# Vector-engine order of work within each step of the decode-attention and HGRN2 mix stage

A Trainium2 kernel in raw Bass, reviewed for correctness before it was run.

## The reference

~~~python
import jax, jax.numpy as jnp
from jax import lax
import numpy as np
D_MODEL = 1024
BATCH = 1
SEQ = 1024
DEPTH = 2
DEC_BATCH = 8
DEC_SEQ = 8
PAST_LEN = 8192
PAGE_SIZE = 128
N_EVEN = (DEPTH + 1) // 2
N_ODD = DEPTH // 2
HG_HEADS = 4
HG_KDIM = 128
HG_VDIM = D_MODEL // 2 // HG_HEADS
HG_QDIM = HG_HEADS * HG_KDIM
HG_WIDTH = HG_HEADS * HG_VDIM
MLA_HEADS = 4
QK_NOPE = 128
QK_ROPE = 64
V_HEAD = 128
Q_LORA = 384
KV_LORA = 256
LAT_DIM = KV_LORA + QK_ROPE
MLA_WIDTH = MLA_HEADS * V_HEAD
MLA_SCALE = (QK_NOPE + QK_ROPE) ** -0.5
ROPE_THETA = 10000.0
Q_BLOCK = 128
NEG_BIG = -1e30
TINY = 1e-30
GLA_HEADS = 4
GLA_KEY = D_MODEL // 2
GLA_VAL = D_MODEL
GLA_HK = GLA_KEY // GLA_HEADS
GLA_HV = GLA_VAL // GLA_HEADS
GATE_RANK = 16
GATE_TAU = 16.0
D_FF = 4 * D_MODEL
CHUNK = 64
EPS = 1e-6
EVEN_SPLIT = [HG_QDIM, HG_QDIM, HG_WIDTH, HG_WIDTH, Q_LORA, KV_LORA, QK_ROPE]
EVEN_COLS = sum(EVEN_SPLIT)
ODD_SPLIT = [GLA_KEY, GLA_KEY, GLA_VAL, GLA_VAL, GATE_RANK]
ODD_COLS = sum(ODD_SPLIT)
kernel_name = 'hybrid_hgrn2_mla_gla_decode_step'
def _split(x, sizes):
    idx = np.cumsum(sizes)[:-1].tolist()
    return jnp.split(x, idx, axis=-1)
def rmsnorm(x, w):
    xf = x.astype(jnp.float32)
    y = xf * lax.rsqrt(jnp.mean(xf * xf, axis=-1, keepdims=True) + EPS)
    return (y * w.astype(jnp.float32)).astype(x.dtype)
def rope(x, pos):
    half = x.shape[-1] // 2
    inv = ROPE_THETA ** (-jnp.arange(half, dtype=jnp.float32) / half)
    ang = pos.astype(jnp.float32)[:, None] * inv[None, :]
    cos = jnp.cos(ang)[:, None, :]
    sin = jnp.sin(ang)[:, None, :]
    x1 = x[..., :half].astype(jnp.float32)
    x2 = x[..., half:].astype(jnp.float32)
    return jnp.concatenate([x1 * cos - x2 * sin, x1 * sin + x2 * cos], axis=-1).astype(x.dtype)
def gated_linear_scan(q, k, v, log_f, s0):
    B, T, H, K = q.shape
    V = v.shape[-1]
    L = min(CHUNK, T)
    n = -(-T // L)
    pad = n * L - T
    def blocks(a):
        a = jnp.pad(a.astype(jnp.float32), ((0, 0), (0, pad), (0, 0), (0, 0)))
        return a.reshape(B, n, L, H, a.shape[-1]).transpose(1, 0, 3, 2, 4)
    qc, kc, vc, gc = blocks(q), blocks(k), blocks(v), blocks(log_f)
    causal = jnp.tril(jnp.ones((L, L), dtype=bool))[:, :, None]
    def step(S, inp):
        qb, kb, vb, gb = inp
        b = jnp.cumsum(gb, axis=2)
        o_inter = jnp.einsum('bhtk,bhkv->bhtv', qb * jnp.exp(b), S)
        diff = b[:, :, :, None, :] - b[:, :, None, :, :]
        decay = jnp.where(causal, jnp.exp(jnp.minimum(diff, 0.0)), 0.0)
        scores = jnp.sum(qb[:, :, :, None, :] * decay * kb[:, :, None, :, :], axis=-1)
        o = o_inter + jnp.einsum('bhts,bhsv->bhtv', scores, vb)
        b_last = b[:, :, -1, :]
        k_dec = kb * jnp.exp(b_last[:, :, None, :] - b)
        S_new = jnp.exp(b_last)[..., None] * S + jnp.einsum('bhsk,bhsv->bhkv', k_dec, vb)
        return S_new, o
    S, o = lax.scan(step, s0.astype(jnp.float32), (qc, kc, vc, gc))
    o = o.transpose(1, 0, 3, 2, 4).reshape(B, n * L, H, V)[:, :T]
    return o.astype(v.dtype), S.astype(s0.dtype)
def hgrn2_mixer(q_raw, f_raw, i_raw, g_raw, lb, norm_w, s0):
    B, T, _ = q_raw.shape
    shp_k = (B, T, HG_HEADS, HG_KDIM)
    z = f_raw.reshape(shp_k).astype(jnp.float32)
    lbh = lb.reshape(HG_HEADS, HG_KDIM).astype(jnp.float32)
    f = lbh + (1.0 - lbh) * jax.nn.sigmoid(z)
    log_f = jnp.log(jnp.maximum(f, TINY))
    k = (1.0 - lbh) * jax.nn.sigmoid(-z)
    q = jax.nn.silu(q_raw.reshape(shp_k)) * (HG_KDIM ** -0.5)
    v = i_raw.reshape(B, T, HG_HEADS, HG_VDIM)
    o, s_new = gated_linear_scan(q, k, v, log_f, s0)
    o = rmsnorm(o, norm_w) * jax.nn.silu(g_raw.reshape(B, T, HG_HEADS, HG_VDIM))
    return o.reshape(B, T, HG_WIDTH), s_new
def mla_attend(q_lat, q_pe, lat, q_pos, k_pos):
    c_kv = lat[..., :KV_LORA]
    k_pe = lat[..., KV_LORA:]
    s = (jnp.einsum('bqhc,bkc->bhqk', q_lat, c_kv, preferred_element_type=jnp.float32)
         + jnp.einsum('bqhr,bkr->bhqk', q_pe, k_pe, preferred_element_type=jnp.float32)) * MLA_SCALE
    s = jnp.where(k_pos[None, :] <= q_pos[:, None], s, NEG_BIG)
    p = jax.nn.softmax(s, axis=-1)
    return jnp.einsum('bhqk,bkc->bqhc', p.astype(lat.dtype), c_kv)
def mla_mixer(c_q, c_kv_raw, k_r, pos, past_lat, q_norm_w, w_uq, kv_norm_w, w_uk, w_uv):
    B, T, _ = c_q.shape
    q = (rmsnorm(c_q, q_norm_w) @ w_uq).reshape(B, T, MLA_HEADS, QK_NOPE + QK_ROPE)
    q_nope = q[..., :QK_NOPE]
    q_pe = rope(q[..., QK_NOPE:], pos)
    c_kv = rmsnorm(c_kv_raw, kv_norm_w)
    k_pe = rope(k_r[:, :, None, :], pos)[:, :, 0, :]
    rows = jnp.concatenate([c_kv, k_pe], axis=-1)
    q_lat = jnp.einsum('bthn,hcn->bthc', q_nope, w_uk)
    if past_lat is None:
        blk = min(Q_BLOCK, T)
        nb = T // blk
        def blockwise(a):
            return a.reshape(B, nb, blk, *a.shape[2:]).swapaxes(0, 1)
        out = lax.map(lambda qs: mla_attend(qs[0], qs[1], rows, qs[2], pos),
                      (blockwise(q_lat), blockwise(q_pe), pos.reshape(nb, blk)))
        out = out.swapaxes(0, 1).reshape(B, T, MLA_HEADS, KV_LORA)
    else:
        lat = jnp.concatenate([past_lat, rows], axis=1)
        k_pos = jnp.arange(lat.shape[1])
        out = mla_attend(q_lat, q_pe, lat, pos, k_pos)
    o = jnp.einsum('bthc,hcv->bthv', out, w_uv)
    return o.reshape(B, T, MLA_WIDTH), rows
def even_mixer(h, pos, past_lat, s0, lb, w_in, hg_norm_w, q_norm_w, w_uq, kv_norm_w, w_uk, w_uv, w_out):
    hq, hf, hi, hg, cq, ckv, kr = _split(h @ w_in, EVEN_SPLIT)
    o_a, s_new = hgrn2_mixer(hq, hf, hi, hg, lb, hg_norm_w, s0)
    o_b, rows = mla_mixer(cq, ckv, kr, pos, past_lat, q_norm_w, w_uq, kv_norm_w, w_uk, w_uv)
    return jnp.concatenate([o_a, o_b], axis=-1) @ w_out, rows, s_new
def gla_mixer(h, s0, w_in, w_a2, b_a, norm_w, w_out):
    B, T, _ = h.shape
    q, k, v, r, a1 = _split(h @ w_in, ODD_SPLIT)
    log_a = jax.nn.log_sigmoid((a1 @ w_a2 + b_a).astype(jnp.float32)) / GATE_TAU
    shp_k = (B, T, GLA_HEADS, GLA_HK)
    o, s_new = gated_linear_scan(q.reshape(shp_k) * (GLA_HK ** -0.5), k.reshape(shp_k),
                                 v.reshape(B, T, GLA_HEADS, GLA_HV), log_a.reshape(shp_k), s0)
    o = rmsnorm(o, norm_w) * jax.nn.silu(r.reshape(B, T, GLA_HEADS, GLA_HV))
    return o.reshape(B, T, GLA_VAL) @ w_out, s_new
def sq_relu_mlp(h, w_up, w_down):
    a = jax.nn.relu(h @ w_up)
    return (a * a) @ w_down
def setup_inputs(seed: int = 0) -> dict:
    key = jax.random.key(seed)
    ks = jax.random.split(key, 25)
    f32 = jnp.float32
    def nrm(k, shape, scale):
        return jax.random.normal(k, shape, f32) * scale
    def gain(k, shape):
        return 1.0 + 0.02 * jax.random.normal(k, shape, f32)
    n_pages = PAST_LEN // PAGE_SIZE
    n_used = DEC_BATCH * n_pages
    n_phys = -(-n_used * 5 // 4)
    page_table = jax.random.permutation(ks[5], n_phys)[:n_used].reshape(DEC_BATCH, n_pages).astype(jnp.int32)
    return {
        'x_prompt': nrm(ks[0], (BATCH, SEQ, D_MODEL), 1.0),
        'x_sample': nrm(ks[1], (DEC_BATCH, DEC_SEQ, D_MODEL), 1.0),
        'cache_mla': nrm(ks[2], (N_EVEN, n_phys, PAGE_SIZE, LAT_DIM), 1.0),
        'state_hgrn': nrm(ks[3], (N_EVEN, DEC_BATCH, HG_HEADS, HG_KDIM, HG_VDIM), 0.5),
        'state_gla': nrm(ks[4], (N_ODD, DEC_BATCH, GLA_HEADS, GLA_HK, GLA_HV), 0.5),
        'page_table': page_table,
        'norm_mix': gain(ks[6], (DEPTH, D_MODEL)),
        'norm_mlp': gain(ks[7], (DEPTH, D_MODEL)),
        'norm_final': gain(ks[8], (D_MODEL,)),
        'w_in_even': nrm(ks[9], (N_EVEN, D_MODEL, EVEN_COLS), D_MODEL ** -0.5),
        'lower_bounds': nrm(ks[10], (N_EVEN, HG_QDIM), 0.5),
        'hgrn_norm': gain(ks[11], (N_EVEN, HG_VDIM)),
        'q_norm': gain(ks[12], (N_EVEN, Q_LORA)),
        'w_uq': nrm(ks[13], (N_EVEN, Q_LORA, MLA_HEADS * (QK_NOPE + QK_ROPE)), Q_LORA ** -0.5),
        'kv_norm': gain(ks[14], (N_EVEN, KV_LORA)),
        'w_uk': nrm(ks[15], (N_EVEN, MLA_HEADS, KV_LORA, QK_NOPE), QK_NOPE ** -0.5),
        'w_uv': nrm(ks[16], (N_EVEN, MLA_HEADS, KV_LORA, V_HEAD), KV_LORA ** -0.5),
        'w_out_even': nrm(ks[17], (N_EVEN, HG_WIDTH + MLA_WIDTH, D_MODEL), (HG_WIDTH + MLA_WIDTH) ** -0.5),
        'w_in_odd': nrm(ks[18], (N_ODD, D_MODEL, ODD_COLS), D_MODEL ** -0.5),
        'w_alpha2': nrm(ks[19], (N_ODD, GATE_RANK, GLA_KEY), GATE_RANK ** -0.5),
        'b_alpha': nrm(ks[20], (N_ODD, GLA_KEY), 0.01),
        'gla_norm': gain(ks[21], (N_ODD, GLA_HV)),
        'w_out_odd': nrm(ks[22], (N_ODD, GLA_VAL, D_MODEL), GLA_VAL ** -0.5),
        'w_up': nrm(ks[23], (DEPTH, D_MODEL, D_FF), D_MODEL ** -0.5),
        'w_down': nrm(ks[24], (DEPTH, D_FF, D_MODEL), D_FF ** -0.5),
    }
def reference(x_prompt, x_sample, cache_mla, state_hgrn, state_gla, page_table, norm_mix, norm_mlp,
              norm_final, w_in_even, lower_bounds, hgrn_norm, q_norm, w_uq, kv_norm, w_uk, w_uv,
              w_out_even, w_in_odd, w_alpha2, b_alpha, gla_norm, w_out_odd, w_up, w_down):
    B, T, _ = x_prompt.shape
    Bd, Td, _ = x_sample.shape
    n_pages = page_table.shape[1]
    past_len = n_pages * PAGE_SIZE
    pos_p = jnp.arange(T)
    pos_s = past_len + jnp.arange(Td)
    p_lb = jax.nn.softmax(lower_bounds.astype(jnp.float32), axis=0)
    lbs = jnp.cumsum(p_lb, axis=0) - p_lb[0]
    zero_hg = jnp.zeros((B, HG_HEADS, HG_KDIM, HG_VDIM), x_prompt.dtype)
    zero_gla = jnp.zeros((B, GLA_HEADS, GLA_HK, GLA_HV), x_prompt.dtype)
    xp, xs = x_prompt, x_sample
    mla_p, mla_s, hg_p, hg_s, gla_p, gla_s = [], [], [], [], [], []
    for layer in range(DEPTH):
        hp = rmsnorm(xp, norm_mix[layer])
        hs = rmsnorm(xs, norm_mix[layer])
        if layer % 2 == 0:
            e = layer // 2
            past = cache_mla[e][page_table].reshape(Bd, past_len, LAT_DIM)
            wts = (lbs[e], w_in_even[e], hgrn_norm[e], q_norm[e], w_uq[e], kv_norm[e],
                   w_uk[e], w_uv[e], w_out_even[e])
            dp, rows_p, sp = even_mixer(hp, pos_p, None, zero_hg, *wts)
            ds, rows_s, ss = even_mixer(hs, pos_s, past, state_hgrn[e], *wts)
            mla_p.append(rows_p)
            mla_s.append(rows_s)
            hg_p.append(sp)
            hg_s.append(ss)
        else:
            o = layer // 2
            wts = (w_in_odd[o], w_alpha2[o], b_alpha[o], gla_norm[o], w_out_odd[o])
            dp, sp = gla_mixer(hp, zero_gla, *wts)
            ds, ss = gla_mixer(hs, state_gla[o], *wts)
            gla_p.append(sp)
            gla_s.append(ss)
        xp = xp + dp
        xs = xs + ds
        xp = xp + sq_relu_mlp(rmsnorm(xp, norm_mlp[layer]), w_up[layer], w_down[layer])
        xs = xs + sq_relu_mlp(rmsnorm(xs, norm_mlp[layer]), w_up[layer], w_down[layer])
    y_prompt = rmsnorm(xp, norm_final)
    y_sample = rmsnorm(xs, norm_final)
    return (y_prompt, y_sample, jnp.stack(mla_p), jnp.stack(mla_s), jnp.stack(hg_p),
            jnp.stack(hg_s), jnp.stack(gla_p), jnp.stack(gla_s))
_drawn_inputs = setup_inputs
def setup_inputs(seed=0):
    import zlib
    import numpy as np
    out = dict(_drawn_inputs(seed))
    spreads = {}
    factors = {'norm_final': 8.93,
     'hgrn_norm': 4.408,
     'q_norm': 8.0,
     'kv_norm': 3.267,
     'b_alpha': 8.0,
     'gla_norm': 27.215,
     'norm_mlp': 2.668}
    for name, (base, spread) in spreads.items():
        noise = np.random.default_rng([zlib.crc32(name.encode()), seed]).standard_normal(out[name].shape)
        drawn = base * np.exp(spread * noise) if base else spread * noise
        out[name] = __import__('jax').numpy.asarray(drawn.astype(out[name].dtype))
    for name, factor in factors.items():
        out[name] = (out[name] * factor).astype(out[name].dtype)
    return out
~~~

## The kernel before

This version passed the check below.

Parts that the change does not touch are left out, as marked.

~~~python
import math
from contextlib import ExitStack
import numpy as np
import concourse.bass as bass
from concourse import mybir
F32 = mybir.dt.float32
F32R = mybir.dt.float32r
I32 = mybir.dt.int32
ACT = mybir.ActivationFunctionType
ALU = mybir.AluOpType
AX = mybir.AxisListType
P = 128
D = 1024
KD = D // P
SEQ = 1024
NB, TS = 8, 8
NS = NB * TS
T = SEQ + NS
HEADS = 4
CHUNKS = [(0, 384), (384, 352), (736, 352)]
NC = len(CHUNKS)
FF = 4096
EVEN_COLS = 2752
ODD_COLS = 3088
Q_LORA, KV_LORA, ROPE = 384, 256, 64
LAT = KV_LORA + ROPE
PAGES = 64
SCALE = (128 + ROPE) ** -0.5
ROPE_THETA = 10000.0
NEG = -1e30
EPS = 1e-6
TINY = 1e-30
GATE_RANK, GATE_TAU = 16, 16.0
LEVELS = [1, 2, 4, 8, 16, 32, 64]
Z_Q, Z_F, Z_I, Z_G, Z_CQ, Z_CKV, Z_KR = 0, 512, 1024, 1536, 2048, 2432, 2688
G_Q, G_K, G_V, G_R, G_A = 0, 512, 1024, 2048, 3072
Z_ROWS = 3072
PRODUCTS = (1, 2, 6, 5, 7, 3, 4)
class Kit:
    pass
class Stage:
# ... lines 42 to 49 left out
    def sb(self, name, shape, dt=F32):
        return self.stack.enter_context(self.nc.sbuf_tensor(f"{self.name}_{name}", shape, dt))
# ... lines 52 to 55 left out
    def ps(self, name, shape, dt=F32):
        return self.stack.enter_context(self.nc.psum_tensor(f"{self.name}_{name}", shape, dt))
    def sem(self, name):
        self.sems.append(self.nc.alloc_semaphore(f"{self.name}_{name}"))
        return self.sems[-1]
    def carried(self, name):
        return self.nc.alloc_semaphore(f"{self.name}_{name}")
# ... lines 63 to 104 left out
def store_stage(nc, K):
    with Stage(nc, "store") as s:
# ... lines 107 to 115 left out
        TILES = 9
# ... lines 117 to 159 left out
class Norm:
    SUMS = [(0, 512), (512, 512), (1024, NS)]
    REST = KD - 1
# ... lines 163 to 246 left out
def first_two_groups(pe, bank, w, x_hi, x_lo, first, xhi_done, xlo_done, summed, norm):
    LAG = 3
    SUMS_AT, LAST_SUM_AT = (5, 7) if norm.own is None else (7, 7)
# ... lines 250 to 269 left out
def mlp_stage(nc, K, name, norm, w_up, w_down, following):
    PAIRS, HALF = FF // (2 * P), T // 2
    C = HALF // 2
    N = len(PRODUCTS)
    at = {p: n for n, p in enumerate(PRODUCTS)}
    BLOCKS, GROUPS = PAIRS // 2, KD // 2
    UNITS = BLOCKS * GROUPS
    PLAIN, CUTS = 2, 4
    B12 = 12
    PARTS = ("11", "21", "12", "22")
    PLAIN_STEPS = [(0, "11", 1), (1, "21", 1), (2, "11", 2), (3, "21", 2), (0, "12", B12), (1, "22", B12), (2, "12", 3), (3, "22", 3)]
    UP = [(m, PLAIN_STEPS[n]) for m in range(PLAIN) for n in range(8)]
    UP += [(m, p) for m in range(PLAIN, PAIRS) for p in PRODUCTS]
    FIRST = 8 * PLAIN
    STEPS_UP = len(UP)
    DOWN = [(v, p) for v in range(UNITS) for p in PRODUCTS]
    STEPS = STEPS_UP + len(DOWN)
    step_up = {s: i for i, s in enumerate(UP)}
    step_down = {s: STEPS_UP + i for i, s in enumerate(DOWN)}
    SLOTS_UP, SLOTS_DOWN = 4, 8
    STARTS = (1, 2, 5)
    HIGHS, LOWS = (1, 2, B12, 3, 5, 6, 7, 4), (1, 2, B12, 3, 5, 7, 6, 4)
    ON_DVE = [n for n in range(N) if n % 2 == 0]
    ON_POOL = [n for n in range(N) if n % 2]
    with Stage(nc, name) as s:
# ... lines 295 to 303 left out
        X = [s.ps(f"X{i}", [P, 2, 512]) for i in range(2)]
        Y, Z = s.ps("Y", [P, 2, 512]), s.ps("Z", [P, 2, 512])
# ... lines 306 to 387 left out
        FORM_OF = {1: "b11", 2: "b21", 3: "b22", 5: "t1", 6: "t2", 7: "b12", 4: "t1"}
# ... lines 389 to 392 left out
        FIRST_FORMS = {1: (0, 0), 2: (1, 0), 3: (1, 1), B12: (0, 1)}
# ... lines 394 to 913 left out
def even_stage(nc, K, M):
    GROUPS = [("q", i) for i in range(HEADS)] + [("cq", i) for i in range(3)] + [("ckv", i) for i in range(2)] + [("kr", 0)]
    GROUPS += [(kind, i) for kind in "fig" for i in range(HEADS)]
    N = len(GROUPS)
    BASE = dict(q=Z_Q, f=Z_F, i=Z_I, g=Z_G, cq=Z_CQ, ckv=Z_CKV, kr=Z_KR)
    at = {name: g for g, name in enumerate(GROUPS)}
    LATENT = range(at["cq", 0], at["kr", 0] + 1)
    STORED = [g for g in range(N) if g not in LATENT]
    SUM_Q, SUM_KV = at["ckv", 0], at["f", 0]
    FORM_Q, FORM_KV = at["ckv", 1], at["f", 1]
    def column(g):
        return BASE[GROUPS[g][0]] + GROUPS[g][1] * P
    with Stage(nc, "even") as s:
# ... lines 927 to 952 left out
        LATENTS = dict(q=(0, 3, Q_LORA, norm_q), kv=(3, 2, KV_LORA, norm_kv))
# ... lines 954 to 1136 left out
def latent_stage(nc, K, M):
    RB = 8
# ... lines 1139 to 1150 left out
    USES = banks_in_order()
# ... lines 1152 to 1375 left out
def prompt_attention_stage(nc, K, M):
    TILES = [(h, qt) for h in range(HEADS) for qt in (range(8) if h % 2 == 0 else range(7, -1, -1))]
    N = len(TILES)
    HALF = 512
    SUM_AT = 6
# ... lines 1381 to 1384 left out
    with Stage(nc, "pattn") as s:
# ... lines 1386 to 1390 left out
        S = [s.ps(f"S{i}", [P, SEQ]) for i in range(2)]
        PT = s.ps("PT", [P, 8, P])
        O = [s.ps(f"O{i}", [P, 512]) for i in range(2)]
# ... lines 1394 to 1564 left out
def even_mix_stage(nc, K, M, following):
    Q = HEADS * TS
    GR, BL = 4, 4
    STEPS = NB * PAGES // (GR * BL)
    PER = STEPS // NB
    GROUPS = STEPS * GR
    RING = 12
    KT = 4
    DVE_UNITS = (1, 3)
# ... lines 1574 to 1577 left out
    FORMS = (0, 1, 2, 2, 3, 4)
    ROWF = BL * LAT
    place = [(n % 2) * 2 + n // 2 for n in range(BL)]
    C = SEQ // P
    L, LS, UC = len(LEVELS) + 1, 4, 4
    SLOTS = 2 * STEPS // HEADS
    LEAD = 4
    VALUES_AT = 5
    def first_level_at(h):
        return 3 if h else 6
    def banks_in_order():
        uses = [(("k", 0, u), "D" if u in DVE_UNITS else "A") for u in range(units(0))]
        def of_slot(slot):
            for h in range(HEADS):
                own = slot + LEAD - SLOTS * h
                if own == VALUES_AT:
                    uses.extend((("v", h, g), "A") for g in range(3))
# ... lines 1595 to 1612 left out
    USES = banks_in_order()
# ... lines 1614 to 1620 left out
    def sigmoids_at(step):
        return any(2 * step + LEAD - SLOTS * h == 14 for h in range(HEADS))
    with Stage(nc, "mix") as s:
        lat = s.sb("lat", [P, RING - M.AHEAD, ROWF])
# ... lines 1625 to 1648 left out
        KB = [s.ps(f"KB{i}", [P, 512]) for i in range(KT)]
        S, O, HB = s.ps("S", [P, 512]), s.ps("O", [P, 512]), s.ps("HB", [P, C, P])
# ... lines 1651 to 1707 left out
        def _(sp):
# ... lines 1709 to 1739 left out
            def slot(n):
                for h in range(HEADS):
                    own_slot = n + LEAD - SLOTS * h
                    if own_slot == 2 and h:
                        store_o(h - 1)
# ... lines 1745 to 1764 left out
            sp.wait_ge(table_in, 16)
            for n in range(-LEAD, 0):
                slot(n)
            for step in range(STEPS):
# ... lines 1769 to 1791 left out
        def _(pool):
# ... lines 1793 to 1826 left out
            def slot(n):
                for h in range(HEADS):
                    own_slot = n + LEAD - SLOTS * h
                    if own_slot == -1 and h:
                        prepare_q(h)
# ... lines 1832 to 1842 left out
            fetch(2)
            for n in range(-2 - LEAD, 0):
                slot(n)
            for step in range(STEPS):
# ... lines 1847 to 1852 left out
        def _(pe):
# ... lines 1854 to 1897 left out
            def value(step):
# ... lines 1899 to 1903 left out
                for h in range(HEADS):
                    if 2 * (step + 1) == SLOTS * h + 16 - LEAD:
                        pe.wait_ge(h_o_out, h + 1)
                    if h and 2 * (step + 1) == SLOTS * h + 4 - LEAD:
                        pe.wait_ge(a_out, L * h + 1)
                for r in range(BL):
# ... lines 1910 to 1922 left out
            def level(h, li):
# ... lines 1924 to 1936 left out
                if li < LS:
                    before = SLOTS * h - LEAD - 1 + (6 + li if li else first_level_at(h))
                    if before // 2:
                        pe.wait_ge(gathered, before // 2)
# ... lines 1941 to 1950 left out
            def head_values(h):
# ... lines 1952 to 1959 left out
                pe.wait_ge(s0_in, 16 * h + 16)
                pe.wait_ge(gathered, (SLOTS * h + 14 - LEAD) // 2)
                pe.matmul(o_sample, v_tok[0:NS, C, :], a[0:NS, C, 0:NS], start=True, stop=False)
                for bi in range(NB):
# ... lines 1964 to 1979 left out
            def slot(n):
                for h in range(HEADS):
                    own_slot = n + LEAD - SLOTS * h
                    if own_slot == first_level_at(h):
                        level(h, 0)
# ... lines 1985 to 2028 left out
        def _(act):
# ... lines 2030 to 2120 left out
            def slot(n):
                for h in range(HEADS):
                    own_slot = n + LEAD - SLOTS * h
                    if own_slot == 16:
                        head_out(h)
# ... lines 2126 to 2139 left out
                for h in range(HEADS):
                    own_slot = n + LEAD - SLOTS * h
                    if own_slot == 17:
                        mean_logs(h)
# ... lines 2144 to 2148 left out
            def after_copies(n):
                for h in range(1, HEADS):
                    if n + LEAD - SLOTS * h == -2:
                        sigmoids(h)
            shift(2, 0, 2, 0)
# ... lines 2154 to 2159 left out
            for u in act_units(0):
                copy_keys(0, u)
            for n in range(-2 - LEAD, -LEAD):
                slot(n)
            for b in range(NB):
                act.wait_ge(nm_made, 1)
                act.activation(pn[:, b, :], sn[:, b, :], ACT.Exp, bias=nm_new[:, b:b + 1], scale=SCALE,
                               accum_out=den_new[:, b:b + 1]).then_inc(pn_made, 1)
            for n in range(-LEAD, 0):
                slot(n)
            for step in range(STEPS):
# ... lines 2171 to 2188 left out
        def _(dve):
# ... lines 2190 to 2216 left out
                                         op0=ALU.mult, op1=ALU.add)
                dve.scalar_tensor_tensor(out=acc[:, b, :], in0=acc[:, b, :], scalar=alpha[:, col], in1=O[:, 0:KV_LORA],
                                         op0=ALU.mult, op1=ALU.add).then_inc(gathered, 1)
            def mix_gate(h):
                dve.wait_ge(f_sig, h)
                dve.tensor_scalar(logf, logf, lb[:, 4, h:h + 1], lb[:, 3, h:h + 1], ALU.mult, ALU.add).then_inc(f_mixed, 1)
                dve.wait_ge(f_mixed, h)
                dve.tensor_scalar(logf, logf, TINY, None, ALU.max).then_inc(f_clamped, 1)
                dve.wait_ge(k_sig, h)
                dve.tensor_scalar(hk, hk, lb[:, 4, h:h + 1], None, ALU.mult).then_inc(k_ready, 1)
            def running_sum(h):
                dve.wait_ge(logged, h)
                dve.tensor_scalar(logf, logf, 0.0, None, ALU.min).then_inc(clamped, 1)
                dve.wait_ge(clamped, h)
                dve.wait_ge(diffed, 7 * h)
                dve.wait_ge(expb_out, h)
                dve.tensor_tensor_scan(hb, starts[:], logf, 0.0, ALU.mult, ALU.add).then_inc(b_made, 1)
            def to_chunk_end(h):
                if h:
                    dve.wait_ge(b_made, h)
                    dve.wait_ge(q_silu, h)
                for t0, t1, w in ((0, SEQ, P), (SEQ, T, TS)):
                    bl = hb[:, t0:t1].rearrange("p (n m) -> p n m", m=w)
                    end = dve.tensor_tensor(soft[:, t0:t1].rearrange("p (n m) -> p n m", m=w),
                                            bl[:, :, w - 1:w].broadcast_to([P, (t1 - t0) // w, w]), bl, ALU.subtract)
                end.then_inc(k_diff, 1)
            def decayed_queries(h):
                dve.wait_ge(expb_out, h + 1)
                if h:
                    dve.wait_ge(q_ready, h)
                dve.tensor_copy(last_dec[:, 0:C], q_dec[:, P - 1:SEQ:P])
                dve.tensor_copy(last_dec[:, C:C + NB], q_dec[:, SEQ + TS - 1:T:TS]).then_inc(last_made, 1)
                dve.wait_ge(last_made, h + 1)
                dve.tensor_tensor(q_dec, hq, q_dec, ALU.mult).then_inc(q_dec_made, 1)
            def decayed_keys(h):
                dve.wait_ge(k_decay, h + 1)
                if h:
                    dve.wait_ge(k_ready, h)
                dve.tensor_tensor(soft, hk, soft, ALU.mult).then_inc(k_dec_made, 1)
            def scale(h, n):
                d, w, z = LEVELS[n], width(n), n % 2
                dve.wait_ge(decayed, 7 * h + n + 1)
                if n == 0 and h:
                    dve.wait_ge(gate_made, h)
                if n == 1 and h:
                    dve.wait_ge(ho_stored, 16 * h)
                if n >= 2:
                    dve.wait_ge(paired, L * h + n)
                dve.tensor_tensor(half(x[z][:, 0:w], d, False), half(dec[:, z, 0:w], d, False),
                                  half(hk[:, 0:w], d, False), ALU.mult)
                dve.tensor_tensor(half(x[z][:, 0:w], d, True), half(dec[:, z, 0:w], d, True),
                                  half(hq[:, 0:w], d, True), ALU.mult).then_inc(x_made, 1)
            def keep(h, li):
                dve.wait_ge(paired, L * h + li + 1)
                if li == 0:
                    if h:
                        dve.wait_ge(h_valued, 2 * h)
                    for g in range(2):
                        dve.copy_predicated(a[:, 4 * g:4 * g + 4, :], levels[:, 0:1, :].broadcast_to([P, 4, P]),
                                            HB[:, 4 * g:4 * g + 4, :])
                    dve.copy_predicated(a[0:NS, C, 0:NS], levels[0:NS, 0, 0:NS], pair[0]).then_inc(a_out, 1)
                    return
                d = LEVELS[li - 1]
                n = P // (2 * d)
                dve.wait_ge(a_out, L * h + li)
                end = dve.copy_predicated(
                    a[:, 0:C, :].rearrange("p c (n m) -> p c n m", m=2 * d)[:, :, :, d:2 * d],
                    half(levels[:, li, :], d, True).unsqueeze(1).broadcast_to([P, C, n, d]),
                    HB[:].rearrange("p c (n m) -> p c n m", m=2 * d)[:, :, :, d:2 * d])
                if li < LS:
                    end = dve.copy_predicated(half(a[0:NS, C, 0:NS], d, True), half(levels[0:NS, li, 0:NS], d, True),
                                              half(pair[li % 2], d, True))
                end.then_inc(a_out, 1)
            def states(h, n):
                dve.wait_ge(*filled(("U", h, n)))
                b = bank_of(("U", h, n))
                if n == 0 and h:
                    dve.wait_ge(state_stored, 16 * h)
                    dve.wait_ge(h_valued, 2 * h)
                for c in range(n * UC, n * UC + UC):
                    u = b[:, (c - n * UC) * P:(c - n * UC + 1) * P]
                    if c == 0:
                        end = dve.tensor_copy(state[:, 0, :], u)
                    else:
                        dve.wait_ge(s_made, C * h + c)
                        end = dve.scalar_tensor_tensor(out=state[:, c, :], in0=state[:, c - 1, :], scalar=last_dec[:, c:c + 1],
                                                       in1=u, op0=ALU.mult, op1=ALU.add)
                    end.then_inc(s_made, 1)
            def sample_states(h):
                dve.wait_ge(h_valued, 2 * h + 2)
                for j in range(2):
                    dve.wait_ge(*filled(("S", h, j)))
                    b = bank_of(("S", h, j))
                    for n in range(4):
                        bi = 4 * j + n
                        end = dve.scalar_tensor_tensor(out=s0[:, bi, :], in0=s0[:, bi, :],
                                                       scalar=last_dec[:, C + bi:C + bi + 1],
                                                       in1=b[:, n * P:(n + 1) * P], op0=ALU.mult, op1=ALU.add)
                    end.then_inc(us_out, 1)
            def normalise(h):
                dve.wait_ge(rstd_out, h + 1)
                dve.wait_ge(h_o_out, h + 1)
                dve.scalar_tensor_tensor(out=ho, in0=ho, scalar=w_norm[:, 0:1], in1=rstd, op0=ALU.mult, op1=ALU.mult
                                         ).then_inc(normed, 1)
            def apply_gate(h):
                dve.wait_ge(gate_made, h + 1)
                dve.wait_ge(normed, h + 1)
                dve.tensor_tensor(ho, ho, gate[:], ALU.mult).then_inc(final, 1)
            def slot(n):
                for h in range(HEADS):
                    own_slot = n + LEAD - SLOTS * h
                    if own_slot == -1 and h:
                        mix_gate(h)
                    if own_slot == 3 and h:
                        running_sum(h)
                    if own_slot == 4:
                        to_chunk_end(h)
                    if own_slot == 5:
                        decayed_queries(h)
                    if own_slot == 6:
                        decayed_keys(h)
                    if own_slot == (4 if h else 7):
                        keep(h, 0)
                    if 8 <= own_slot <= 14:
                        keep(h, own_slot - 7)
                    if 6 <= own_slot <= 12:
                        scale(h, own_slot - 6)
                    if own_slot == 18:
                        normalise(h)
                for h in range(HEADS):
                    if n + LEAD - SLOTS * h == 19:
                        apply_gate(h)
            def bank_slot(n):
                for h in range(HEADS):
                    own_slot = n + LEAD - SLOTS * h
                    if own_slot == 11:
                        states(h, 0)
                    if own_slot == 13:
                        states(h, 1)
                    if own_slot == 17:
                        sample_states(h)
            dve.memset(q[ROPE:P, 2, :, :], 0.0).then_inc(q_made, 1)
            for form in (3, 6):
                dve.memset(q[0:ROPE, form, :, :], 0.0).then_inc(q_made, 1)
            dve.tensor_copy(q[:, 0:2, :, :], M.qs[:, 0:2, :, :, :].rearrange("p c b h t -> p c b (h t)")).then_inc(q_made, 1)
            dve.tensor_tensor(fold[:], K.ident[:, 0:Q], K.ident[:, Q:2 * Q], ALU.add).then_inc(fold_made, 1)
            for n in (2, 3):
                dve.wait_ge(fold_made, n - 1)
                dve.tensor_tensor(fold[:], fold[:], K.ident[:, n * Q:(n + 1) * Q], ALU.add).then_inc(fold_made, 1)
            for u in DVE_UNITS:
                copy_keys(0, u)
            dve.wait_ge(mask_in, 16)
            dve.wait_ge(sn_made, 1)
            dve.tensor_tensor(sn, S[0:Q, :].rearrange("p (b t) -> p b t", b=NB), newmask, ALU.add).then_inc(sn_masked, 1)
            dve.wait_ge(sn_masked, 1)
            dve.tensor_reduce(m_new[:], sn, AX.X, ALU.max).then_inc(sn_topped, 1)
            dve.wait_ge(sn_topped, 1)
            dve.tensor_scalar(nm_new[:], m_new[:], -SCALE, None, ALU.mult).then_inc(nm_made, 1)
            dve.wait_ge(cleared, 1)
            dve.wait_ge(h_norm, 16)
            dve.wait_ge(h_const, 16)
            for n in range(-2 - LEAD, -LEAD):
                slot(n)
            for n in range(-LEAD, 0):
                slot(n)
            for step in range(STEPS):
                later = step + 1 < STEPS
                slot(2 * step)
                maxima(step)
                if later:
                    copy_keys(step + 1, 1)
                if step:
                    gather(step - 1)
                if later:
                    copy_keys(step + 1, 3)
                slot(2 * step + 1)
                bank_slot(2 * step + 1)
            gather(STEPS - 1)
def odd_stage(nc, K, G, following):
    GROUPS = [("R", 0), ("R", 1), ("A", 0), ("R", 2), ("R", 3), ("R", 4)]
    for h in range(HEADS):
        GROUPS += [("Q", h), ("K", h), ("V", h)]
    GROUPS += [("V", i) for i in range(HEADS, 2 * HEADS)] + [("R", i) for i in range(5, 2 * HEADS)]
    N = len(GROUPS)
    BASE = dict(Q=G_Q, K=G_K, V=G_V, R=G_R, A=G_A)
    at = {name: g for g, name in enumerate(GROUPS)}
    GATE = at["A", 0]
    LOGITS_AFTER = GATE + 1
    GATE_COLS, QUARTERS = 32, 4
    ZB, DB = 6, 4
    FORMS = len(LEVELS) + 2
    K_DEC, Q_DEC = len(LEVELS), len(LEVELS) + 1
    LS = 4
    BEFORE_STORES = GATE + 3
    def column(g):
        kind, i = GROUPS[g]
        return BASE[kind] + i * P
    def place(g):
        return g - (1 if g > GATE else 0)
    def forms_at(g, c):
        for h in range(HEADS):
            n = 3 * (g - at["V", h]) + c
            if 0 <= n < FORMS:
                return [(h, n)]
        return []
    def forms_of(g):
        return [f for c in range(NC) for f in forms_at(g, c)]
    def gates_at(g, c):
        n = 3 * (g - at["Q", 0]) + c - 1
        return [n] if 0 <= n < HEADS else []
    def width(n):
        return T if n + 1 < LS or n >= K_DEC else SEQ
    with Stage(nc, "odd") as s:
        x_hi, x_lo = s.sb("x_hi", [P, KD, T], F32R), s.sb("x_lo", [P, KD, T], F32R)
        raw = [K.first[:].rearrange("p (k n) -> p k n", n=P), s.sb("raw", [P, KD, P])[:]]
        w_hi, w_lo = s.sb("w_hi", [P, 2, KD, P], F32R), s.sb("w_lo", [P, 2, KD, P], F32R)
        bank = [[s.ps(f"bank{i}{c}", [P, 512]) for c in range(NC)] for i in range(2)]
        zout, norm = s.sb("zout", [P, ZB, T]), Norm(s, K, G.f[:, 0, :])
        b = G.f[:, DB:DB + HEADS, :]
        w2, bias = s.sb("w2", [P, HEADS * P]), s.sb("bias", [P, HEADS])
        w_gate = s.sb("w_gate", [P, KD, GATE_COLS])
        last_dec, starts = G.last_dec, G.starts
        rstd, a1 = norm.rstd, K.acc
        forms = [G.f[:, i, :] for i in range(DB)]
        logits = norm.psum
        high, low = split_x(K, 2, x_hi, x_lo)
        raw_in = [s.sem("raw_in0"), s.sem("raw_in1")]
        hi_done, lo_done = s.sem("hi_done"), s.sem("lo_done")
        summed, evacuated = s.sem("summed"), s.sem("evacuated")
        xhi_done, xlo_done = s.sem("xhi_done"), s.sem("xlo_done")
        z_out = G.z_out = [s.carried(f"z_out{i}") for i in range(ZB)]
        G.z_stored = [16 * len([g for g in range(N) if g != GATE and place(g) % ZB == i]) for i in range(ZB)]
        G.v_stored = [(z_out[place(at["V", i]) % ZB], 16 * (place(at["V", i]) // ZB + 1)) for i in range(2)]
        gate_in, starts_in, logit_made, biased = (s.sem(n) for n in ("gate_in", "starts_in", "logit_made", "biased"))
        abs_out, sig_out, soft_out, log_sig, clamped, b_made = (s.sem(n) for n in (
            "abs_out", "sig_out", "soft_out", "log_sig", "clamped", "b_made"))
        diffed, decayed, form_made, last_made, scan_in = (s.sem(n) for n in (
            "diffed", "decayed", "form_made", "last_made", "scan_in"))
        form_out = [s.sem(f"form_out{i}") for i in range(DB)]
        following_in, cleared = s.sem("following_in"), s.sem("cleared")
        first = FirstWeights(s, K.first, *(v[:, 0].rearrange("p k n -> p (k n)") for v in (w_hi, w_lo)), hi_done, lo_done)
        block = s.block()
        wv = K.w_in_odd[0].rearrange("(k p) n -> p k n", p=P)
        def half(ap, m, second):
            return ap.rearrange("p (n m) -> p n m", m=2 * m)[:, :, m:2 * m] if second else \
                ap.rearrange("p (n m) -> p n m", m=2 * m)[:, :, 0:m]
        def form(h, n):
            return forms[(FORMS * h + n) % DB]
        def form_free(eng, h, n):
            e = FORMS * h + n
            if e >= DB:
                eng.wait_ge(form_out[e % DB], 16 * (e // DB))
            else:
                eng.wait_ge(b_made, HEADS)
        @block.sync
        def _(sp):
            def load(g):
                i = g % 2
                w = GATE_RANK if g == GATE else P
                sp.dma_start(raw[i][:, :, 0:w], wv[:, :, column(g):column(g) + w]).then_inc(raw_in[i], 16)
            def store(g):
                if g == GATE:
                    return
                i = place(g) % ZB
                sp.wait_ge(evacuated, 3 * g + 9)
                sp.dma_start(K.z[column(g):column(g) + P, :], zout[:, i, :]).then_inc(z_out[i], 16)
            def store_form(h, n):
                e = FORMS * h + n
                sp.wait_ge(form_made, e + 1)
                sp.dma_start(K.forms[h, n, :, 0:width(n)], form(h, n)[:, 0:width(n)]).then_inc(form_out[e % DB], 16)
            def load_scan():
                for i in range(DB):
                    sp.wait_ge(form_out[i], 16 * len(range(i, FORMS * HEADS, DB)))
                for kind in "KQ":
                    n = place(at[kind, 0])
                    sp.wait_ge(z_out[n % ZB], 16 * (n // ZB + 1))
                for n in range(G.FB):
                    src = K.z[column(at["KQ"[n], 0]):column(at["KQ"[n], 0]) + P, :] if n < 2 else \
                        K.forms[0, n - 2, :, 0:width(n - 2)]
                    sp.dma_start(G.f[:, n, 0:src.shape[-1]], src).then_inc(scan_in, 16)
                sp.dma_start(G.levels, K.c_levels).then_inc(scan_in, 16)
            load(1)
            sp.dma_start(K.x_save, K.xT[:]).then_inc(scan_in, 16)
            sp.dma_start(G.own[:], K.c_own).then_inc(scan_in, 16)
            sp.wait_ge(cleared, 2)
            for j in range(QUARTERS):
                sp.dma_start(w2[j * GATE_COLS:j * GATE_COLS + GATE_RANK, :], K.w_alpha2[0]).then_inc(gate_in, 16)
            with nc.allow_non_contiguous_dma(reason="a column of b_alpha for each head, once"):
                sp.dma_start(bias[:], K.b_alpha[0].rearrange("(h p) -> p h", p=P)).then_inc(gate_in, 16)
            sp.dma_start(starts[:], K.c_starts).then_inc(starts_in, 16)
            for g in range(2, BEFORE_STORES):
# ... lines 2508 to 2580 left out
        def _(dve):
# ... lines 2582 to 2622 left out
            def scale(h, n):
# ... lines 2624 to 2630 left out
                if n == Q_DEC:
                    C = SEQ // P
# ... lines 2633 to 2729 left out
def gla_stage(nc, K, G):
    VC = 2
    V = VC * P
    C = SEQ // P
    L, LS = len(LEVELS) + 1, 4
    ITEMS, FB, RB = L + 1, G.FB, 5
    QW = 32
    K_DEC, Q_DEC = len(LEVELS), len(LEVELS) + 1
    UC = 512 // V
    SLOTS = L
# ... lines 2740 to 2751 left out
    def banks_in_order():
        uses = []
        for p in range(HEADS + 1):
            for i in range(SLOTS):
                if p and i == sample_slot(p):
                    uses.append((("oq", p - 1, 0), "A"))
# ... lines 2758 to 2771 left out
    USES = banks_in_order()
# ... lines 2773 to 2778 left out
    with Stage(nc, "gla") as s:
# ... lines 2780 to 2790 left out
        HB, PB = s.ps("HB", [P, C, P]), s.ps("PB", [P, 512])
# ... lines 2792 to 2828 left out
        def _(sp):
# ... lines 2830 to 2870 left out
            for p in range(HEADS + 1):
                for i in range(SLOTS):
                    if p < HEADS:
                        if i == 0:
# ... lines 2875 to 2886 left out
        def _(pool):
# ... lines 2888 to 2914 left out
            for p in range(HEADS + 1):
                for i in range(SLOTS):
                    if 0 < p < HEADS and i == 5:
                        sum_squares(p - 1)
                    if p < HEADS and i == min(slot_of("v", p) + 1, SLOTS - 1):
                        own_values(p)
                    if p and i == update_slot(p) + (2 if p < HEADS else 0):
# ... lines 2922 to 2929 left out
        def _(pe):
# ... lines 2931 to 3026 left out
            for p in range(HEADS + 1):
                for i in range(SLOTS):
                    if p and i == sample_slot(p):
                        sample_queries(p - 1)
# ... lines 3031 to 3048 left out
        def _(act):
# ... lines 3050 to 3108 left out
            for p in range(HEADS + 1):
                for i in range(SLOTS):
                    if p and i == sample_slot(p):
                        queries_out(p - 1)
# ... lines 3113 to 3125 left out
        def _(dve):
            def keep(h, li):
                dve.wait_ge(paired, L * h + li + 1)
                a_h = a[:, h % 2, :, :]
# ... lines 3130 to 3198 left out
            for p in range(HEADS + 1):
                for i in range(SLOTS):
                    if p < HEADS:
                        keep(p, i)
                    if state_groups(p, i):
                        states(p, state_groups(p, i))
# ... lines 3205 to 3211 left out
def even_out_stage(nc, K, M, following):
    N, GR = KD, 4
    Q = HEADS * TS
    SLOT = [0, 1, 2, 7, 3, 4, 5, 6]
    ORDER = [(0, 0), (0, 1), (0, 2), (1, 0), (1, 1), (1, 2)]
    def count(g, c):
        return ORDER.index((g, c)) + 1 if g < 2 else 3 * g + c + 1
    with Stage(nc, "evenout") as s:
# ... lines 3220 to 3229 left out
        A, B = s.ps("A", [P, 512]), s.ps("B", [P, 512])
# ... lines 3231 to 3441 left out
def odd_out_stage(nc, K, G, following):
    N, VC, LAST = KD, 2, 6
    V = VC * P
    with Stage(nc, "oddout") as s:
# ... lines 3446 to 3557 left out
        def _(pe):
# ... lines 3559 to 3567 left out
            LAG, MEANS_AT = 2, 1
# ... lines 3569 to 3597 left out
def first_mixers(nc, K, between, following):
    with ExitStack() as stack:
        M = Kit()
        def keep(on, name, shape, dt=F32):
            return on.enter_context(nc.sbuf_tensor(f"mla_{name}", shape, dt))
        M.wuv, M.rows_new = keep(stack, "wuv", [P, 2, HEADS, P]), keep(stack, "rows_new", [NS, LAT])
        M.ckv_new, M.kpe_new = keep(stack, "ckv_new", [P, 2, NS]), keep(stack, "kpe_new", [P, NS])
        M.qs = keep(stack, "qs", [P, 3, NB, HEADS, TS])
        M.AHEAD, M.COME, M.TWICE = 4, 3, tuple(step for step in range(NB * PAGES // 16) if step % 2 == 0 and step)
        M.HQ, M.LOGF, M.HK, M.HB, M.SIG = 0, 1, 2, 3, 6
        M.lb = keep(stack, "lb", [P, 5, HEADS])
        M.lat, M.index = keep(stack, "lat", [P, M.AHEAD, 4 * LAT]), keep(stack, "index", [P, NB * PAGES // 4], I32)
        with ExitStack() as prompt:
            M.diag = keep(prompt, "diag", [P, P])
            M.w_uq, M.wuk = keep(prompt, "w_uq", [P, 3, HEADS, 192]), keep(prompt, "wuk", [P, 2 * HEADS, P])
            M.cos, M.sin, M.rot = (keep(prompt, n, [P, w]) for n, w in (("cos", T), ("sin", T), ("rot", P)))
            even_stage(nc, K, M)
            M.ckv, M.kpe = K.xT[:, 3:5, :], K.xT[:, 5, :]
            M.rows, M.qn, M.qpe = (keep(prompt, n, w) for n, w in (
                ("rows", [P, 8, LAT]), ("qn", [P, HEADS, T]), ("qpe", [P, 2, T])))
            M.kn, M.v = keep(prompt, "kn", [P, HEADS, SEQ]), keep(prompt, "v", [P, 8, HEADS * P])
            latent_stage(nc, K, M)
            prompt_attention_stage(nc, K, M)
        Q, M.PER = HEADS * TS, PAGES // 16
        M.fold, M.acc = keep(stack, "fold", [P, Q]), keep(stack, "acc", [P, NB, KV_LORA])
        M.m, M.den = keep(stack, "m", [P, NB * M.PER]), keep(stack, "den", [P, NB * M.PER])
        M.pn, M.m_new, M.den_new = keep(stack, "pn", [Q, NB, NS]), keep(stack, "m_new", [Q, NB]), keep(stack, "den_new", [Q, NB])
        even_mix_stage(nc, K, M, between)
        even_out_stage(nc, K, M, following)
def second_mixer(nc, K, between, following):
    with ExitStack() as stack:
        G = Kit()
        def keep(name, shape, dt=F32):
            return stack.enter_context(nc.sbuf_tensor(f"gla_{name}", shape, dt))
        G.FB = 8
        G.f, G.starts = keep("f", [P, G.FB, T]), keep("starts", [P, T])
        G.last_dec, G.own = keep("last_dec", [P, HEADS, SEQ // P + NB]), keep("own", [NS, NB])
        L = len(LEVELS) + 1
        G.levels = G.starts[:, 0:L * P].bitcast(I32).rearrange("p (l t) -> p l t", l=L)
        G.w_norm, G.rstd = keep("w_norm", [P, 2]), keep("rstd", [P, T])
        G.last_gate, G.last_sq, G.last_o = (G.f[:, i:i + 2, :] for i in (0, 2, 4))
        odd_stage(nc, K, G, between)
        gla_stage(nc, K, G)
        odd_out_stage(nc, K, G, following)
def program(nc, K):
    with ExitStack() as stack:
        def keep(name, shape, dt=F32):
            return stack.enter_context(nc.sbuf_tensor(name, shape, dt))
        K.xT = keep("xT", [P, KD, T])
        K.ident, K.ones = keep("ident", [P, P]), keep("ones", [P, P])
        K.norms, K.eps = keep("norms", [P, 4, KD]), keep("eps", [P, 1])
        K.first, K.acc = keep("first", [P, KD * P]), keep("acc", [P, T])
        def columns(w):
            return w[:, 0:P].rearrange("(k p) n -> p k n", p=P)
# ... lines 3652 to 3659 left out
def constants():
# ... lines 3661 to 3664 left out
    cos = np.tile(np.cos(ang), (4, 1)).astype(f)
    sin = np.tile(np.concatenate([-np.sin(ang), np.sin(ang)]), (2, 1)).astype(f)
# ... lines 3667 to 3693 left out
OUTPUTS = dict(y_prompt=(1, SEQ, D), y_sample=(NB, TS, D), mla_rows_prompt=(1, 1, SEQ, LAT),
# ... lines 3695 to 3697 left out
def bind(nc, a, o):
    K = Kit()
# ... lines 3700 to 3712 left out
    K.z = nc.dram_tensor("projections", [Z_ROWS, T], F32, kind="Internal").ap()
    K.mix = nc.dram_tensor("mixed", [D, T], F32, kind="Internal").ap()
    K.forms = nc.dram_tensor("forms", [HEADS, len(LEVELS) + 2, P, T], F32, kind="Internal").ap()
    K.hidden = nc.dram_tensor("hidden", [len(PRODUCTS), FF // (2 * P), P, T // 2], F32, kind="Internal").ap()
    K.x_save = nc.dram_tensor("residual", [P, KD, T], F32, kind="Internal").ap()
# ... lines 3718 to 3723 left out
def kernel(**inputs):
# ... lines 3725 to 3731 left out
    a = {n[3:]: nc.dram_tensor(n, x.shape, mybir.dt.from_np(x.dtype), kind="ExternalInput").ap()
         for n, x in arrays.items()}
    o = {n: nc.dram_tensor(f"out_{n}", shape, F32, kind="ExternalOutput").ap() for n, shape in OUTPUTS.items()}
# ... lines 3735 to 3738 left out
~~~

## The change

The change reorders the vector engine's queue in `even_mix_stage`. `keep`, which selects a level's scores out of PSUM, moves into `keep_slot`, called at the head of the step and again ahead of `gather(step - 1)`, so PE gets `a_out` sooner and can start the next level. `to_chunk_end`, which nothing on the vector engine needs until the following slot, moves behind the attention work into `chunk_end_slot`. The arithmetic is unchanged; only the order of issue differs.

~~~diff
--- before.py
+++ after.py
@@ -2328,25 +2328,30 @@
                     if own_slot == -1 and h:
                         mix_gate(h)
                     if own_slot == 3 and h:
                         running_sum(h)
-                    if own_slot == 4:
-                        to_chunk_end(h)
                     if own_slot == 5:
                         decayed_queries(h)
                     if own_slot == 6:
                         decayed_keys(h)
-                    if own_slot == (4 if h else 7):
-                        keep(h, 0)
-                    if 8 <= own_slot <= 14:
-                        keep(h, own_slot - 7)
                     if 6 <= own_slot <= 12:
                         scale(h, own_slot - 6)
                     if own_slot == 18:
                         normalise(h)
                 for h in range(HEADS):
                     if n + LEAD - SLOTS * h == 19:
                         apply_gate(h)
+            def keep_slot(n):
+                for h in range(HEADS):
+                    own_slot = n + LEAD - SLOTS * h
+                    if own_slot == (4 if h else 7):
+                        keep(h, 0)
+                    if 8 <= own_slot <= 14:
+                        keep(h, own_slot - 7)
+            def chunk_end_slot(n):
+                for h in range(HEADS):
+                    if n + LEAD - SLOTS * h == 4:
+                        to_chunk_end(h)
             def bank_slot(n):
                 for h in range(HEADS):
                     own_slot = n + LEAD - SLOTS * h
                     if own_slot == 11:
@@ -2380,16 +2385,19 @@
             for n in range(-LEAD, 0):
                 slot(n)
             for step in range(STEPS):
                 later = step + 1 < STEPS
+                keep_slot(2 * step)
                 slot(2 * step)
                 maxima(step)
                 if later:
                     copy_keys(step + 1, 1)
+                keep_slot(2 * step + 1)
                 if step:
                     gather(step - 1)
                 if later:
                     copy_keys(step + 1, 3)
+                chunk_end_slot(2 * step)
                 slot(2 * step + 1)
                 bank_slot(2 * step + 1)
             gather(STEPS - 1)
 def odd_stage(nc, K, G, following):
~~~

## The check

The check is the build for the chip, then a run in the instruction-level simulator with its race detector on. The run must end, and the outputs must be finite and agree with the reference within bounds. The ways it can end:

A. it passes
B. a data race: two accesses to the same memory (SBUF, PSUM or DRAM) that nothing orders, a PSUM bank conflict among them
C. a semaphore race: a wait that different increments can meet, or an increment or clear that is not ordered with a wait and can change what the wait sees
D. deadlock or hang: instructions wait on each other for ever, whether the build finds the cycle, the simulator stops, or the run times out
E. NaN or inf turns up in an output or on the way
F. wrong values: finite, but they differ from the reference by more than the check allows
G. a read of memory that was never written or still holds another tile's data, or an access out of bounds
H. the build refuses the kernel: no space, an operand or instruction that the hardware rules do not allow, or a check of the builder such as low-precision accumulation
I. the chip stops the program with an error

## The review, before the run

**Trip counts.** STEPS = 8·64/16 = 32, SLOTS = 16, LEAD = 4, so own_slot = n + 4 − 16h. `to_chunk_end` fires at n = 0, 16, 32, 48. All are even and all lie in the main loop, so `chunk_end_slot(2 * step)` catches each one. The first `keep` is at n = 3 and the last at n = 58, and `keep_slot` runs for both parities. No call is lost or doubled, and the totals of `a_out` and `k_diff` are unchanged.

**to_chunk_end.** It still follows `running_sum(h)` (n = 16h−1) and precedes `decayed_queries(h)` (n = 16h+1). It reads `hb` and writes `soft` behind the same waits. A later `k_diff` can only hurt if ACT waits for it ahead of something that `maxima`, `copy_keys` or `gather` needs. ACT's step body is not shown, so a small deadlock risk remains.

**keep at even n.** It was already near the front of the step. Only its order against `to_chunk_end(h)` changes, and the two share no buffer.

**keep at odd n, deadlock.** `keep(h, li)` at slot 2s+1 needs PE's `level(h, li)` from slot 2s. That level needs `scale` from an earlier vector slot and `gathered` ≥ s−1, both already issued. There is no cycle here.

**keep at odd n, PSUM.** This place deserves the least trust. `keep` for `li < LS` reads `pair[li % 2]`. The definition of `pair` is not shown, but S (512 columns of scores) and HB (8×128) are full. `gather` reads only `O[:, 0:KV_LORA]`, so bank O has free columns. Only for `li < LS` does `level` execute `pe.wait_ge(gathered, before // 2)`, which makes sense only if `pair` lies in the bank that `gather` reads. So `pair` is in O, beside the attention values.

That wait also fixes PE's order. At n = 2s it asks for s−1 gathers and at n = 2s+1 for s. Hence `value(s-1)`, which writes O, runs between PE's slot(2s) and slot(2s+1).

What kept each `pair` read apart from the next `value`:
- li = 0, h ≥ 1: written at 16h−1. `value(8h-1)` has the explicit `pe.wait_ge(a_out, L * h + 1)`.
- li = 1 and 3: written in odd slots. The next level sits in the even slot before the next `value` and must wait for `a_out`, because it overwrites HB.
- li = 2 (and li = 0 for h = 0): written in the even slot, immediately before `value(s-1)`. No wait in `value` covers it. It was safe because `keep` ran after `gather(s-1)`, which itself waits for `value(s-1)`.

The change puts `keep_slot(2 * step + 1)` ahead of `gather(step - 1)` and removes that last order.

With numbers: PE's `level(0,0)` is at n = 2 in step 1, then `value(0)` follows. The vector engine now runs `keep(0,0)` (n = 3) before `gather(0)`. It waits only for `paired` ≥ 1, then reads `pair[0]` while PE may be writing O for `value(0)`. The same happens for `keep(h,2)` at n = 16h+5 against `value(8h+1)`, for every head. No semaphore orders either pair of accesses.

The columns differ, so the bytes do not overlap. The Trainium skill's PSUM page says a TensorE write and a VectorE access in one bank and quadrant collide even at disjoint columns. `value` covers all partitions and `pair` covers 0–63, so the quadrants overlap.

**Other keeps.** li = 4 and 6 read only HB, which the next level overwrites after `a_out`. That is safe. `a` is guarded by `h_valued`, as before.

**Numerics, shapes, space.** These are untouched. `start=True` in `value` clears written-bits, not the data in `pair`, so wrong values are not the first symptom.

Chances: A 9%, B 79%, C 2%, D 7%, E 0.5%, F 1%, G 0.5%, H 0.5%, I 0.5%.

Forecast: B

## The result

The version failed with a data race.

~~~text
PsumBankConflict: PSUM bank conflict (core 0): DVE READ(mix_O) and the earlier PE WRITE(mix_O) both use PSUM bank 5, partitions 0-31, and nothing orders them: the earlier instruction is PE instruction #2428 and engine DVE is only synchronized with PE instructions through #2415. Two engines may not access one 2048-byte PSUM bank within the same 32-partition quadrant at the same time, reads included and whether or not their bytes overlap (here partitions 0-31 on PE and 0-63 on DVE): the bank is one single-ported RAM per partition and the hardware does not arbitrate. On trn2 the NEFF runs to completion and NRT reports TRAINIUM_NC_ERROR_TYPE_PSUM_COLLISION (NRT_EXEC_COMPLETED_WITH_ERR, code 1004), a colliding read can return corrupted data and a colliding Activation or DVE write is mostly dropped; measured for every pairing of a PE write, an Activation read or write and a DVE read or write in one block, clean across quadrants and across banks. Order the two with a semaphore wait, or put them on different banks. (neuron-cc's scheduler fences such pairs, in a pass concourse does not run; Tile serializes the accesses to each PSUM bank.)
Prior Instruction I-7694 :  PE Matmult out=[dt.float32@mix_O_set:[[512, 32], [1, 256]]] in=[dt.float32@mla_lat_set+960:[[5120, 128], [1, 256]], dt.float32@mix_pT_set+384:[[512, 128], [1, 32]]] start_tensor_calc=False stop_tensor_calc=True tile_size=(128, 32) tile_position=(0, 0) 
Current Instruction I-12016 : DVE CopyPredicated out=[dt.float32@mix_a_set+1024:[[1152, 64], [1, 64]]] in=[dt.int32@first_set:[[1024, 64], [1, 64]], dt.float32@mix_O_set+256:[[512, 64], [1, 64]]]  update:S[mix_a_out]++1
  Fil
~~~

## The repair

A later version passed the same check. Against the failing version:

~~~diff
--- before.py
+++ after.py
@@ -2268,31 +2268,35 @@
                                   half(hq[:, 0:w], d, True), ALU.mult).then_inc(x_made, 1)
             def keep(h, li):
                 dve.wait_ge(paired, L * h + li + 1)
                 if li == 0:
                     if h:
                         dve.wait_ge(h_valued, 2 * h)
                     for g in range(2):
                         dve.copy_predicated(a[:, 4 * g:4 * g + 4, :], levels[:, 0:1, :].broadcast_to([P, 4, P]),
                                             HB[:, 4 * g:4 * g + 4, :])
-                    dve.copy_predicated(a[0:NS, C, 0:NS], levels[0:NS, 0, 0:NS], pair[0]).then_inc(a_out, 1)
                     return
                 d = LEVELS[li - 1]
                 n = P // (2 * d)
                 dve.wait_ge(a_out, L * h + li)
                 end = dve.copy_predicated(
                     a[:, 0:C, :].rearrange("p c (n m) -> p c n m", m=2 * d)[:, :, :, d:2 * d],
                     half(levels[:, li, :], d, True).unsqueeze(1).broadcast_to([P, C, n, d]),
                     HB[:].rearrange("p c (n m) -> p c n m", m=2 * d)[:, :, :, d:2 * d])
-                if li < LS:
-                    end = dve.copy_predicated(half(a[0:NS, C, 0:NS], d, True), half(levels[0:NS, li, 0:NS], d, True),
-                                              half(pair[li % 2], d, True))
-                end.then_inc(a_out, 1)
+                if li >= LS:
+                    end.then_inc(a_out, 1)
+            def keep_pair(h, li):
+                if li == 0:
+                    dve.copy_predicated(a[0:NS, C, 0:NS], levels[0:NS, 0, 0:NS], pair[0]).then_inc(a_out, 1)
+                    return
+                d = LEVELS[li - 1]
+                dve.copy_predicated(half(a[0:NS, C, 0:NS], d, True), half(levels[0:NS, li, 0:NS], d, True),
+                                    half(pair[li % 2], d, True)).then_inc(a_out, 1)
             def states(h, n):
                 dve.wait_ge(*filled(("U", h, n)))
                 b = bank_of(("U", h, n))
                 if n == 0 and h:
                     dve.wait_ge(state_stored, 16 * h)
                     dve.wait_ge(h_valued, 2 * h)
                 for c in range(n * UC, n * UC + UC):
                     u = b[:, (c - n * UC) * P:(c - n * UC + 1) * P]
                     if c == 0:
@@ -2337,22 +2341,33 @@
                         scale(h, own_slot - 6)
                     if own_slot == 18:
                         normalise(h)
                 for h in range(HEADS):
                     if n + LEAD - SLOTS * h == 19:
                         apply_gate(h)
             def keep_slot(n):
                 for h in range(HEADS):
                     own_slot = n + LEAD - SLOTS * h
-                    if own_slot == (4 if h else 7):
+                    if own_slot == 4 and h:
                         keep(h, 0)
+                        keep_pair(h, 0)
                     if 8 <= own_slot <= 14:
                         keep(h, own_slot - 7)
+                        if own_slot < 7 + LS and own_slot % 2 == 0:
+                            keep_pair(h, own_slot - 7)
+            def keep_late(n):
+                for h in range(HEADS):
+                    own_slot = n + LEAD - SLOTS * h
+                    if own_slot == 7 and h == 0:
+                        keep(h, 0)
+                        keep_pair(h, 0)
+                    if own_slot == 9:
+                        keep_pair(h, 2)
             def chunk_end_slot(n):
                 for h in range(HEADS):
                     if n + LEAD - SLOTS * h == 4:
                         to_chunk_end(h)
             def bank_slot(n):
                 for h in range(HEADS):
                     own_slot = n + LEAD - SLOTS * h
                     if own_slot == 11:
                         states(h, 0)
@@ -2388,18 +2403,19 @@
                 later = step + 1 < STEPS
                 keep_slot(2 * step)
                 slot(2 * step)
                 maxima(step)
                 if later:
                     copy_keys(step + 1, 1)
                 keep_slot(2 * step + 1)
                 if step:
                     gather(step - 1)
+                keep_late(2 * step + 1)
                 if later:
                     copy_keys(step + 1, 3)
                 chunk_end_slot(2 * step)
                 slot(2 * step + 1)
                 bank_slot(2 * step + 1)
             gather(STEPS - 1)
 def odd_stage(nc, K, G, following):
     GROUPS = [("R", 0), ("R", 1), ("A", 0), ("R", 2), ("R", 3), ("R", 4)]
     for h in range(HEADS):
~~~

## Which parts matter

Each of these was run through the same check:

- only the part of the repair at lines 2277 to 2277 (from `dve.copy_predicated(a[0:NS, C, 0:NS], levels[0:NS, 0, 0:NS], pair[0]).`) of the failing version: deadlocked ("DeadlockException: Deadlock detected! / simulate(): machine quiescent with 41 timeline(s) still parked — deadlock: /   core 0 I-11111: parked on SemWait { wait: SyncWait { sync_type: semaphore, id: 132, ant_name: Some("mix_turned"), wait_mode: sem_ge_imm, wait_value: Some(26), wait_reg: None }, receive_overhead_ns: 4 }")
- only the part of the repair at lines 2286 to 2289 (from `if li < LS:`) of the failing version: failed with a data race, as before
- the repair without its part at lines 2277 to 2277 (from `dve.copy_predicated(a[0:NS, C, 0:NS], levels[0:NS, 0, 0:NS], pair[0]).`) of the failing version: failed with a data race ("RaceCondition: Single-core race (core 0) / WRITE(mix_a) without proper synchronization with prior op WRITE(mix_a) which is DVE instruction #353, but this WRITE is only synchronized with DVE instructions through #346. / Prior Instruction I-12018 : DVE CopyPredicated out=[dt.float32@mix_a_set+1024:[[1152, 64], [1, 64]]] in=[dt.int32@first_set:[[1024, 64], [1, 64]], dt.float32@mix_O_set+256:[[512, 64], [1, 64]]]  update:S[mix_a_out]++1")
- the repair without its part at lines 2397 to 2397 (from `if later:`) of the failing version: deadlocked ("DeadlockException: Deadlock detected! / simulate(): machine quiescent with 41 timeline(s) still parked — deadlock: /   core 0 I-11111: parked on SemWait { wait: SyncWait { sync_type: semaphore, id: 132, ant_name: Some("mix_turned"), wait_mode: sem_ge_imm, wait_value: Some(26), wait_reg: None }, receive_overhead_ns: 4 }")

## Why

The fault is one reordering in the vector engine's step loop. `keep_slot(2 * step + 1)` now stands ahead of `gather(step - 1)`. Before the change, the odd-slot `keep` came after that gather.

The message identifies the access. The vector instruction writes `mix_a_set+1024` as 64×64. With C = 8 that is `a[0:NS, C, 0:NS]`, without the half-width pattern of later levels, so it is the `li == 0` copy from `pair[0]`. Its source is `mix_O_set+256`, so `pair[0]` lies in bank O, behind the 256 columns that the attention values use. The PE instruction is a matmul writing columns 0-255 of the same bank, partitions 0-31.

For h ≥ 1, `value` holds PE back at step 8h−1 with `pe.wait_ge(a_out, L * h + 1)`. That leaves h = 0:

- PE runs `level(0, 0)` at n = 2 (own slot 6), in step 1. There `before // 2` is 0, so it does not wait for `gathered`.
- PE goes on to `value(0)`, which writes O. No shown wait makes it stop for `keep(0, 0)`.
- The vector engine runs `keep(0, 0)` at n = 3 (own slot 7), also in step 1. It waits only for `paired` ≥ 1, which is level 0 and nothing later.
- `gather(0)`, which follows `value(0)`, is now issued afterwards.

The read of `pair[0]` and the writes of `value(0)` are therefore unordered. This fits the tool: the vector engine is synchronised with PE through #2415, and the matmul is #2428. The bytes differ, but the rule is per bank and quadrant. By the same count `keep(h, 2)` at n = 16h+5 is exposed to `value(8h+1)`. No run reported that pair by itself.

The repair splits the O-bank copies into `keep_pair`. It runs the two exposed ones, (0, 0) and (h, 2), in `keep_late`, after `gather(step - 1)`. That restores the order through the gather, so it is a cure and does not merely silence the check. Copies for h ≥ 1 at level 0 and for levels 1 and 3 stay early and pass.

The part runs show that the pieces belong together:

- Only the removal at 2277: level 0 no longer increments `a_out`. In vector order `keep(0, 0)` comes first and `keep(0, 1)`, with `dve.wait_ge(a_out, L * h + li)`, next. It waits for 1, and nothing supplies it. The run deadlocked.
- Only 2286-2289: the level-0 read stays early, and the race remains.
- Repair without 2277: `keep` and `keep_pair` write the same part of `a` with no wait between. That is a new race on `mix_a`, caused by the doubling.
- Repair without the `keep_late` call: `keep(0, 0)` is never issued, and `keep(0, 1)` again waits for an increment that never comes. The run deadlocked.

Moving `to_chunk_end` and the even-slot `keep_slot` is innocent, since the repair keeps both. Keeping the HB half of `keep(h, 2)` early is not part of the cure. Moving `keep_slot(2 * step + 1)` back behind `gather(step - 1)` should also do; not run.

Not settled: the engine behind the parked `mix_turned` wait, and the exact waits inside `gather` and `level`, whose lines are partly left out.

## On a chip

It could do harm on a chip. The Trainium skill's PSUM page says a TensorE write and a VectorE read in one bank and quadrant, even at disjoint columns, raise a collision error while the program runs to its end, and that colliding reads mostly return wrong data. Here that could put wrong scores into `a` for the sample tokens; whether the two accesses really meet in time on hardware was not run.

## The review in hindsight

The review was right, and it named the very pair of accesses that the tool reported. The deciding step was to ask why `level` waits on `gathered` only for `li < LS`. From that, and from the free columns of O, it concluded that `pair` shares a bank with the attention values although the definition of `pair` is left out; `mix_O_set+256` confirms it for `pair[0]`.

It then went level by level, asking what had kept each read apart from the next `value`. It found that only level 0 of head 0 and level 2 had relied on standing behind `gather(step - 1)`. The repair moves exactly those two.

Its claim that levels 1 and 3 are safe rested on a wait on `a_out` inside `level` that is not shown. The repaired version leaves those copies early and passes, which supports it.

## What to carry to other kernels

When work on one engine's queue moves ahead of another item, list the waits inside that item: later work may have relied on them without waiting itself. For PSUM, check by bank and 32-partition quadrant, because a small tile in the spare columns of a busy bank can conflict with another engine's unordered access to the same bank and quadrant, even at other columns. When a step is split in two, move its semaphore increment with the half that finishes last and call each half exactly once; three of the four part runs here deadlocked or raced for want of that.
